# A change to a kernel

A Trainium2 kernel in Tile. Each change is traced through the code before it is run; then its result is given, and at the end why.

## The inputs

From the reference program:

~~~python
D_MODEL = 1024
BATCH = 1
SEQ = 256
DEPTH = 2
GRID_W = 64
CTX_LEN = 256
NORM_EPS = 1e-6
MLA_HEADS = 8
MLA_Q_RANK = 256
MLA_KV_RANK = 128
MLA_NOPE = 64
MLA_ROPE = 32
MLA_V = 64
MLA_WIDTH = MLA_HEADS * MLA_V
ROPE_BASE = 10000.0
Q_BLOCK = 128
POOL_WINDOWS = (2, 4, 8, 16)
POOL_WIDTH = 512
POOL_GROUP = POOL_WIDTH // len(POOL_WINDOWS)
GLA_HEADS = 4
GLA_DK = 64
GLA_DV = 128
GLA_KW = GLA_HEADS * GLA_DK
GLA_WIDTH = GLA_HEADS * GLA_DV
GLA_GATE_RANK = 16
GLA_TAU = 16.0
GLA_CHUNK = 64
N_BRANCH = 3
IN_NAMES = ('mla_q', 'mla_kv', 'mla_kr', 'mla_gate', 'pool_x', 'pool_gate',
            'gla_q', 'gla_k', 'gla_v', 'gla_af', 'gla_ab', 'gla_gate', 'merge')
IN_SIZES = (MLA_Q_RANK, MLA_KV_RANK, MLA_ROPE, MLA_WIDTH, POOL_WIDTH, POOL_WIDTH,
            GLA_KW, GLA_KW, GLA_WIDTH, GLA_GATE_RANK, GLA_GATE_RANK, GLA_WIDTH, N_BRANCH * D_MODEL)
D_IN = sum(IN_SIZES)
DEPTH_2 = 1
RWKV_WIDTH = D_MODEL // 2
RWKV_HEAD = 64
DECAY_RANK = 64
AAA_RANK = 64
def setup_inputs(seed=0):
    out = dict(first_inputs(seed))
    for name, value in second_inputs(seed + 1).items():
        if name != "x":
            out[name + "_2"] = value
    return out
def setup_inputs(seed=0):
    import zlib
    import numpy as np
    out = dict(_drawn_inputs(seed))
    spreads = {}
    factors = {'mla_q_norm': 8.0,
     'mla_kv_norm': 4.345,
     'gla_af_b': 3.654,
     'gla_ab_b': 3.695,
     'b_gate_2': 8.0,
     'rwkv_w2_2': 8.0,
     'rwkv_lnx_b_2': 4.798,
     's5_a_re_2': 200.0,
     's5_b_glu_2': 8.0,
     'ffn_conv_b_2': 3.582,
     's5_a_im_2': 36.768,
     's5_b_re_2': 50.632,
     's5_b_im_2': 51.384,
     's5_c_re_2': 50.936,
     's5_c_im_2': 50.888,
     's5_log_step_2': 39.232}
    for name, (base, spread) in spreads.items():
        noise = np.random.default_rng([zlib.crc32(name.encode()), seed]).standard_normal(out[name].shape)
        drawn = base * np.exp(spread * noise) if base else spread * noise
        out[name] = jnp.asarray(drawn.astype(out[name].dtype))
    for name, factor in factors.items():
        out[name] = (out[name] * factor).astype(out[name].dtype)
    return out
~~~

## The kernel

This version passes the check below. Parts that the changes do not touch are left out, as marked.

~~~python
from collections import deque
from contextlib import ExitStack
import numpy as np
import concourse.bass as bass
import concourse.tile as tile
from concourse import mybir
F32 = mybir.dt.float32
F32R = mybir.dt.float32r
I32 = mybir.dt.int32
U8 = mybir.dt.uint8
AF = mybir.ActivationFunctionType
ALU = mybir.AluOpType
AX = mybir.AxisListType.X
P = 128
# ... lines 15 to 99 left out
CH = 64
def _constants2():
# ... lines 102 to 105 left out
    tt = i % CH
    up = (tt[:, None] < t[None]).astype(np.float32)
# ... lines 108 to 139 left out
def host_unit(inp, key):
    kind = key[0]
    if kind == "mod":
        _, l, ch, half = key
        w = inp["mod_w"][l][half * 512:(half + 1) * 512, ch * 512:(ch + 1) * 512]
        return np.ascontiguousarray(w.reshape(4, P, 512).transpose(1, 0, 2)).reshape(P, UNIT)
    if kind == "win":
        _, l, a, b = key
        w = inp["w_in"][l]
        return _fill([_w_tile(_win_cols(w, *t), slice(None)) for t in (a, b) if t])
    if kind == "glav":
        _, l, half = key
# ... lines 152 to 163 left out
    if kind == "br":
        _, l, b, j = key
        w = inp[("w_branch_mla", "w_branch_pool", "w_branch_gla")[b]][l]
        return _fill([_w_tile(w, slice(P * i, P * (i + 1))) for i in range(j, j + 4)])
    if kind == "wo":
        _, l, j = key
# ... lines 170 to 215 left out
def block2_vectors(inp):
    g = lambda n: np.asarray(inp[n + "_2"])[0]
    v = Layout()
    for a, n in (("mpre", "norm_mix_pre"), ("mpost", "norm_mix_post"), ("fpre", "norm_ffn_pre"),
# ... lines 220 to 242 left out
class Col:
    def __init__(self, ap, slot, state):
        self.ap, self.slot, self.state = ap, slot, state
class Arena:
    def __init__(self, pool, n):
        self.pool, self.n = pool, n
        self.free = deque(range(n))
        self.slot, self.halves = {}, deque()
        self.low, self.count = n, 0
    def get(self, dt=F32):
        i = self.free.popleft()
        self.low = min(self.low, len(self.free))
        t = self.pool.tile([P, 512], dt, tag=f"s{i}", name=f"s{i}_{self.count}")
        self.count += 1
        self.slot[id(t)] = (i, t)
        return t
    def put(self, *ts):
        for t in ts:
            self.free.append(self.slot.pop(id(t))[0])
    def cols(self, n):
        if n == 512:
            t = self.get()
            return Col(t, t, None)
        if not self.halves:
            t = self.get()
            self.halves += [Col(t[:, 0:256], t, 0), Col(t[:, 256:512], t, 1)]
        return self.halves.popleft()
    def drop(self, *cs):
        for c in cs:
            if c.state is None:
                self.put(c.slot)
                continue
            mate = next((m for m in self.halves if m.slot is c.slot), None)
            if mate is not None:
                self.halves.remove(mate)
                self.put(c.slot)
            else:
                self.halves.append(c)
class B:
    def __init__(self, tc, ap, lay, ctx):
        self.tc, self.nc, self.ap, self.lay = tc, tc.nc, ap, lay
        self.order = []
        e = ctx.enter_context
        self.cp = e(tc.tile_pool(name="cp", bufs=1))
# ... lines 287 to 289 left out
        self.sm = e(tc.tile_pool(name="sm", bufs=4))
# ... lines 291 to 293 left out
        self.pmm = e(tc.tile_pool(name="pmm", bufs=4, space=bass.MemoryType.PSUM))
        self.pa = e(tc.tile_pool(name="pa", bufs=2, space=bass.MemoryType.PSUM))
        self.pb = e(tc.tile_pool(name="pb", bufs=2, space=bass.MemoryType.PSUM))
        self.S = Arena(e(tc.tile_pool(name="ar", bufs=1)), NSLOT)
        self.nlo, self.lo_every = 0, 4
# ... lines 299 to 303 left out
        self.vecs, self.mod = {}, {}
# ... lines 305 to 317 left out
    def _v(self, key, name, i):
        o, n = self.lay[key].at[name]
        t = self.vecs[key]
        return t[:, o:o + n] if i is None else t[:, o + i:o + i + 1]
    def unit(self, key):
        i = len(self.order)
        self.order.append(key)
        t = self.raw.tile([P, UNIT], F32, tag="raw", name=f"raw{i}")
        self.nc.sync.dma_start(t, self.ap["wts"][i])
        return t
    def unit_slots(self, key, n=4):
        i = len(self.order)
        self.order.append(key)
        ts = [self.S.get() for _ in range(n)]
# ... lines 332 to 342 stand in the diff
    def split_act(self, hi, lo, src):
        self.nc.scalar.copy(hi, src)
        self.nc.vector.tensor_sub(lo, src, hi)
    def mm3(self, ps, w, xs, cols, off=0, m=P, start=True, stop=True):
        hi, lo = w
        n, last = 0, 3 * len(xs) - 1
        for k, (xh, xl) in enumerate(xs):
            a, b = hi[:, off + k * m:off + (k + 1) * m], lo[:, off + k * m:off + (k + 1) * m]
            for u, v in ((a, xh), (a, xl), (b, xh)):
                self.nc.tensor.matmul(ps, u, v[:, cols], start=start and n == 0, stop=stop and n == last)
                n += 1
    def after(self, ts, value):
        c = self.sm.tile([P, 1], F32, tag="after", name="after")
        for i, t in enumerate(ts):
# ... lines 357 to 360 left out
    def token_sums(self, ps, c0, *accs, f=None):
        n = accs[0].shape[-1] // P
        f = self.ones[:, 0:1] if f is None else f
        for t in range(n):
            for i, a in enumerate(accs):
# ... lines 366 to 368 left out
    def bcast(self, r, n, pool):
        pb = pool.tile([P, 512], F32, tag="p", name="ps_rb")
        for i in range(n):
            self.nc.tensor.transpose(pb[:, i * P:(i + 1) * P], r[:, i:i + 1].broadcast_to((P, P)), self.ident)
        return pb
# ... lines 374 to 378 left out
        ps = pool.tile([P, 512], F32, tag="p", name="ps_ss")
        n = self.token_sums(ps, 0, acc)
        return self.bcast(self.rstd_cols(ps[:, :n], n, dim), n, pool)
    def rsqrt(self, m, n):
# ... lines 383 to 385 left out
        u = self.sm.tile([P, 16], F32, tag="u", name="u")[:, :n]
        nc.vector.tensor_scalar(r.bitcast(I32), m.bitcast(I32), -0.5, 1597463007.0, ALU.mult, ALU.add)
        nc.vector.tensor_mul(t, r, r)
        nc.vector.tensor_mul(t, t, m)
        nc.vector.scalar_tensor_tensor(r, t, -3.0, r, ALU.add, ALU.mult)
        nc.vector.tensor_mul(t, r, r)
# ... lines 392 to 398 stand in the diff
        n = ps.shape[-1]
        k = len(st["out"])
        if k == 0:
            st["acc"] = [S.cols(n) for _ in range(3 if nxt else 1)]
        terms = [S.cols(n) if k else a for a in st["acc"]]
        nc.scalar.activation(terms[0].ap, ps, AF.Square)
        o_ = S.cols(n)
        for i in range(n // 256):
            c = slice(256 * i, 256 * i + 256)
            if k == 7:
                nc.vector.tensor_scalar(o_.ap[:, c], ps[:, c], gain(k, i), None, ALU.mult)
            else:
                nc.scalar.mul(o_.ap[:, c], ps[:, c], gain(k, i))
        if nxt:
            for i in range(n // 256):
                c = slice(256 * i, 256 * i + 256)
                nc.vector.tensor_mul(terms[1].ap[:, c], o_.ap[:, c], xs[i][k])
            nc.scalar.activation(terms[2].ap, o_.ap, AF.Square)
        if k == 7:
            st["last"] = terms
        elif k:
            for e, a, t in zip((nc.vector, nc.gpsimd, nc.gpsimd), st["acc"], terms):
                e.tensor_add(a.ap, a.ap, t.ap)
            S.drop(*terms)
        st["out"].append(o_)
    def boundary(self, st, A, n, nxt=True):
        nc = self.nc
        sums = [(a.ap, t.ap) for a, t in zip(st["acc"], st["last"])]
        ps = self.pa.tile([P, 512], F32, tag="p", name="ps_ss")
        self.token_sums(ps, 0, *sums[0], f=self.c("mean"))
        m = self.sm.tile([P, 16], F32, tag="m", name="m")[:, :n]
        nc.vector.tensor_scalar(m, ps[:, :n], EPS, None, ALU.add)
        r = self.rsqrt(m, n)
        pr = self.bcast(r, n, self.pa)
        if not nxt:
            self.S.drop(*st["acc"], *st["last"])
            return pr, None, None
        ps = self.pb.tile([P, 512], F32, tag="p", name="ps_ss")
        self.token_sums(ps, 0, *sums[1], f=self.c("mean2"))
        self.token_sums(ps, n, *sums[2], f=self.c("mean"))
        self.S.drop(*st["acc"], *st["last"])
        t = self.sm.tile([P, 16], F32, tag="bt", name="bt")[:, :n]
        new = self.sm.tile([P, 16], F32, tag="bA", name="bA")[:, :n]
        nc.vector.tensor_mul(t, r, ps[:, n:2 * n])
        nc.vector.tensor_add(t, t, ps[:, :n])
        nc.vector.tensor_mul(t, t, r)
        nc.vector.tensor_add(new, A, t)
        pr2 = self.bcast(self.rsqrt(new, n), n, self.pb)
        return pr, pr2, new
def weave(chain, nc_, filler, nf):
    done = i = 0
    for _ in chain:
        i += 1
        while done * nc_ < i * nf and next(filler, 1) is None:
            done += 1
    for _ in filler:
        done += 1
    LOG.append(("weave", i, done))
def mix(a, c):
    for _ in a:
        next(c, None)
        yield
    for _ in c:
        yield
def mod_chunk(b, l, ch):
    nc = b.nc
    v = b.vec(f"l{l}")
    if l not in b.mod:
        b.mod[l] = [b.cp.tile([P, 8, 2], F32, name=f"{n}{l}") for n in ("shift", "G", "GP")]
    out = b.mod[l][ch // 2][:, 4 * (ch % 2):4 * (ch % 2) + 4]
    ps = b.pmm.tile([P, 512], F32, tag="p", name="pmod")
    for half in range(2):
        w = b.unit(("mod", l, ch, half))
# ... lines 472 to 475 left out
    nc.scalar.copy(t, ps)
    for q in range(4):
        nc.tensor.matmul(ps[:, 2 * q:2 * q + 2], t[:, q * P:(q + 1) * P], b.c("sel2"), start=True, stop=True)
    b.S.put(t)
    col = lambda n, o: v(n)[:, o:o + 4].unsqueeze(2).broadcast_to((P, 4, 2))
    nc.vector.tensor_tensor(out, ps[:, :8].rearrange("p (a c) -> p a c", c=2), col("modb", 4 * ch), ALU.add)
    if ch // 2 == 1:
        nc.vector.tensor_scalar(out, out, 1.0, None, ALU.add)
# ... lines 484 to 514 stand in the diff
    ALLC, XC = slice(0, 512), slice(256, 512)
    QC = ALLC if full else XC
    seqs = (0, 1) if full else (1,)
    q0 = 0 if full else 256
    NQ = 512 - q0
    v = b.vec(f"l{l}")
    if st is None:
        for ch in (0, 2):
            mod_chunk(b, l, ch)
        load_x(b, xs)
        ps = b.pa.tile([P, 512], F32, tag="p", name="ps_ss")
        for s_ in range(2):
            acc, t = S.cols(256), S.cols(256)
            for k in range(8):
                nc.scalar.activation((t if k else acc).ap, xs[s_][k], AF.Square)
                if k:
                    nc.vector.tensor_add(acc.ap, acc.ap, t.ap)
            b.token_sums(ps, 2 * s_, acc.ap, f=b.c("mean"))
            S.drop(acc, t)
        A = b.sm.tile([P, 16], F32, tag="bA", name="bA")[:, :4]
        nc.vector.tensor_scalar(A, ps[:, :4], EPS, None, ALU.add)
# ... lines 536 to 565 stand in the diff
        return ps
    def win_pair(a, c, cols_a, cols_c):
        u = b.unit(("win", l, a, c))
        for i, (tt, cols) in enumerate(((a, cols_a), (c, cols_c))):
            w = b.split(u[:, i * 1024:(i + 1) * 1024], 1024)
            yield column(w, f"z{l}_{tt[0]}{tt[1]}", cols)
    def win2(name, t, cols):
        return win_pair((name, t), (name, t + 1), cols, cols)
    misc = S.get()
    nc.scalar.copy(misc, pss[0])
    zkv, skv = S.get(), S.get()
    nc.scalar.activation(zkv, pss[1], AF.Identity, bias=b.c("zero"), scale=v("kvn", 0))
    nc.scalar.activation(skv, pss[1], AF.Square)
# ... lines 579 to 588 stand in the diff
        nc.scalar.activation(a[:, QC], ps[:, QC], AF.Identity, bias=b.c("zero"), scale=v("qn", i))
        nc.scalar.activation(s[:, QC], ps[:, QC], AF.Square)
        zq.append(a)
        sq.append(s)
    uq = b.unit_slots(("uq", l))
    ukv = b.unit_slots(("ukv", l))
    poolw = ukv[3]
    def mla_prep():
# ... lines 597 to 600 left out
        nc.vector.tensor_add(sq[0][:, QC], sq[0][:, QC], sq[1][:, QC])
        rq = b.rstd(sq[0][:, QC], 256, b.pb)
        qtab = S.get()
        nc.vector.tensor_mul(qtab[:, QC], b.c("rope")[:, QC], rq[:, :512 - q0])
# ... lines 605 to 608 left out
        ps = b.pa.tile([P, 512], F32, tag="p", name="pkr")
# ... lines 610 to 612 left out
        nc.scalar.copy(kr, ps)
        vt = []
        for t in range(4):
# ... lines 616 to 618 left out
            nc.scalar.copy(s, ps)
# ... lines 620 to 623 left out
    def head_scores(hd, qtab, kr):
        ps = b.pa.tile([P, 512], F32, tag="p", name="pq")
        for k in range(2):
            o = (hd % 2) * 256 + k * P
            nc.tensor.matmul(ps[:, QC], uq[hd // 2][:, o:o + P], zq[k][:, QC], start=k == 0, stop=k == 1)
        qh = S.get()
        nc.vector.tensor_mul(qh[:, QC], ps[:, QC], qtab[:, QC])
        ps = b.pa.tile([P, 512], F32, tag="p", name="pk")
# ... lines 632 to 640 left out
        pr = {}
        for sq_ in seqs:
            nk = 512 if sq_ else 256
            for qt in range(2):
# ... lines 645 to 650 left out
                p = S.cols(nk)
                nc.scalar.activation(p.ap, ps[:, :nk], AF.Exp, bias=mx[:, 0:1], scale=MLA_SCALE, accum_out=mx[:, 1:2])
                nc.vector.reciprocal(mx[:, 1:2], mx[:, 1:2])
                nc.vector.tensor_scalar(p.ap, p.ap, mx[:, 1:2], None, ALU.mult)
                pr[sq_, qt] = p
        S.put(qh, kh)
        return pr
    def head_values(hd, pr, vt, py):
        rows = slice(64 * (hd % 2), 64 * (hd % 2) + 64)
        for sq_ in seqs:
            nk = 512 if sq_ else 256
            for kp in range(nk // 256):
                ps = b.pa.tile([P, 512], F32, tag="p", name="ptr")
                for kk in range(2):
                    for qt in range(2):
                        o = (2 * kp + kk) * P
                        nc.tensor.transpose(ps[:, kk * 256 + qt * P:kk * 256 + (qt + 1) * P],
                                            pr[sq_, qt].ap[:, o:o + P], b.ident)
                pt = S.get()
                nc.scalar.copy(pt, ps)
# ... lines 671 to 675 left out
            S.drop(pr[sq_, 0], pr[sq_, 1])
    def silu2(ps):
        g = S.cols(NQ)
        nc.scalar.activation(g.ap, ps[:, QC], AF.Tanh, scale=0.5)
        nc.vector.scalar_tensor_tensor(g.ap, g.ap, 1.0, ps[:, QC], ALU.add, ALU.mult)
        return g
    def finish(y):
        hi, lo = S.get(F32R), S.get(F32R)
        b.split_act(hi[:, QC], lo[:, QC], y.ap)
        S.drop(y)
        return hi, lo
    ymla, mgate = [], []
    def mla_gates():
        for p2 in range(2):
            for ps in win2("mla_gate", 2 * p2, QC):
                mgate.append(silu2(ps))
                yield
    def mla_chain():
# ... lines 694 to 696 left out
        py = None
        def values(hd, pr):
            nonlocal py
            if hd % 2 == 0:
                py = b.pb.tile([P, 512], F32, tag="p", name="py")
            head_values(hd, pr, vt, py)
            if hd % 2:
                g = mgate[hd // 2]
                nc.vector.scalar_tensor_tensor(g.ap, py[:, QC], 0.5, g.ap, ALU.mult, ALU.mult)
                ymla.append(finish(g))
        for hd in range(8):
            pr = head_scores(hd, qtab, kr)
# ... lines 709 to 743 left out
        nc.vector.tensor_scalar(psh, v("ps"), 0.5, None, ALU.mult)
# ... lines 745 to 779 left out
    def gla_cols():
        for ps in win2("gla_q", 0, QC):
# ... lines 782 to 785 left out
        gv.extend(S.get() for _ in range(4))
        for half in range(2):
            u = b.unit(("glav", l, half))
            ws = [b.split(u[:, i * 1024:(i + 1) * 1024], 1024) for i in range(2)]
            for t in range(4):
# ... lines 791 to 799 left out
                nc.scalar.copy(gv[t][:, half * 256:half * 256 + 256], ps[:, :256])
                if t % 2:
                    yield
    def gla_decay():
# ... lines 804 to 815 left out
        for e in es:
            nc.scalar.activation(e, e, AF.Ln, bias=one)
        for e, a in zip(es, la):
# ... lines 819 to 821 left out
    def gla_head(hd):
        rows = slice(64 * (hd % 2), 64 * (hd % 2) + 64)
        qs, ks = q2[hd // 2], k2[hd // 2]
        U, Rr = la[hd], S.get()
        tot = b.sm.tile([P, 2], F32, tag="tot", name="tot")
        for s_ in range(2):
            c = slice(256 * s_, 256 * s_ + 256)
# ... lines 829 to 833 left out
        nc.scalar.copy(R3[:, :, 1:256], U3[:, :, 0:255])
        nc.vector.tensor_copy(U[64:128], Rr[64:128])
        yield
        bias = b.sm.tile([P, 2], F32, tag="bias", name="bias")
        nc.vector.tensor_mul(bias[:, 0:1], tot[:, 0:1], b.c("sgn")[:, 1:2])
        nc.vector.tensor_mul(bias[:, 1:2], tot[:, 1:2], b.c("sgn")[:, 3:4])
        ek = S.get()
        nc.scalar.activation(ek[:, 0:256], U[:, 0:256], AF.Exp, bias=bias[:, 0:1], scale=b.c("sgn")[:, 0:1])
        nc.scalar.activation(ek[:, 256:512], U[:, 256:512], AF.Exp, bias=bias[:, 1:2], scale=b.c("sgn")[:, 2:3])
        for d in range(2):
            o = slice(64 * d, 64 * d + 64)
            eng = nc.gpsimd if o == rows else nc.vector
            eng.tensor_mul(ek[o, 0:256], ek[o, 0:256], ks[rows, 0:256])
            eng.tensor_mul(ek[o, 256:512], ek[o, 256:512], qs[rows, 256:512])
        ps = b.pb.tile([P, 512], F32, tag="p", name="pst")
        for t in range(2):
            nc.tensor.transpose(ps[:, t * P:(t + 1) * P], ek[:, t * P:(t + 1) * P], b.ident)
        nc.scalar.copy(ek[:, 0:256], ps[:, 0:256])
        for t in range(2):
            nc.tensor.matmul(ps[:, 256:384], ek[:, t * P:(t + 1) * P], gv[t][:, hd * P:(hd + 1) * P],
                             start=t == 0, stop=t == 1)
        nc.scalar.copy(ek[:, 0:P], ps[:, 256:384])
        yield
        A, Ao = S.get(), S.get()
        pd = b.pb.tile([P, 512], F32, tag="p", name="pd")
        tiles = [t for t in range(4) if t // 2 in seqs]
        lo = tiles[0] * P
# ... lines 861 to 863 left out
        nc.scalar.mul(A[:, lo:], pd[:, lo:], 2.0)
# ... lines 865 to 867 left out
        for lv in range(8):
# ... lines 869 to 877 left out
            Z, K_ = b.zb[b.nz % 3], b.kz[b.nz % 3]
# ... lines 879 to 886 left out
            ps = b.pb.tile([P, 512], F32, tag="p", name="plv")
# ... lines 888 to 891 left out
            if lv < 7:
                mk = b.mask[:, lv * P:(lv + 1) * P].unsqueeze(1).broadcast_to((P, n // P, P))
                nc.vector.copy_predicated(A[:, lo:].rearrange("p (t i) -> p t i", i=P), mk,
                                          ps[:, lo:].rearrange("p (t i) -> p t i", i=P))
            else:
                nc.scalar.copy(Ao[:, lo:], ps[:, lo:])
            yield
        po = b.pb.tile([P, 512], F32, tag="p", name="po")
        for t in tiles:
            c = slice(t * P, (t + 1) * P)
            hv = slice(hd * P, (hd + 1) * P)
            nc.tensor.matmul(po[:, c], gv[t][:, hv], A[:, c], start=True, stop=False)
            nc.tensor.matmul(po[:, c], gv[t ^ 1][:, hv], Ao[:, c], start=False, stop=t < 2)
            if t >= 2:
                nc.tensor.matmul(po[:, c], ek[:, 0:P], ek[:, c], start=False, stop=True)
        S.put(A, Ao, U, Rr, ek)
        o_, s_ = S.cols(NQ), S.cols(NQ)
        nc.scalar.activation(s_.ap, po[:, QC], AF.Square)
        nc.scalar.mul(o_.ap, po[:, QC], v("gn", 0))
        r_ = b.rstd(s_.ap, P, b.pb)
        nc.vector.tensor_mul(o_.ap, o_.ap, r_[:, :NQ])
        S.drop(s_)
        yield
        return o_
# ... lines 916 to 927 stand in the diff
                o_ = outs[2 * p2 + i]
                nc.vector.scalar_tensor_tensor(g.ap, o_.ap, 0.5, g.ap, ALU.mult, ALU.mult)
                S.drop(o_)
                ygla.append(g)
    def cat(*gens):
        for g in gens:
# ... lines 934 to 941 left out
    if full:
        masks()
    def mods():
        for ll, ch in [(l, 4), (l, 5)] + [(1, ch) for ch in (0, 2, 1, 3) if full]:
            mod_chunk(b, ll, ch)
            yield
    weave(mla_chain(), 20, cat(mla_gates(), mods(), gla_cols()), 16 if full else 12)
    weave(gla_chain(), 48, cat(merge(0, ymla), pooling(), merge(1, ypool)), 24)
    if full:
        b.lo_every = 1 << 30
        weave(s5_prepare(b), 19, merge(2, ygla), 8)
        b.lo_every = 4
    else:
        for _ in merge(2, ygla):
            pass
    for t in h:
        S.put(*t)
    merged = []
    for j in range(8):
        hi, lo = S.get(F32R), S.get(F32R)
        nc.scalar.mul(hi[:, QC], mg[j].ap, 0.5)
        nc.vector.scalar_tensor_tensor(lo[:, QC], mg[j].ap, 0.5, hi[:, QC], ALU.mult, ALU.subtract)
# ... lines 964 to 982 stand in the diff
        xs[s_] = []
        for k2 in range(4):
            t = b.slot[s_][k2]
            b.nc.sync.dma_start(t, b.ap["xc"][s_, k2])
            xs[s_] += [t[:, 0:256], t[:, 256:512]]
def first_block(b):
    nc = b.nc
    th = b.S.get()
    tv = th[:, :256].rearrange("p (k c) -> p k c", c=32)
    nc.sync.dma_start(b.sc, b.ap["cc"])
    nc.scalar.activation(tv, b.sc, AF.Tanh, scale=0.5)
# ... lines 994 to 1009 stand in the diff
    nc = b.nc
    t = lambda nm: b.sm.tile([P, 16], F32, tag=nm, name=nm)[:, :n]
    k, r, p, x0 = t("ex_k"), t("ex_r"), t("ex_p"), t("ex_x")
    ki = b.sm.tile([P, 16], I32, tag="ex_i", name="ex_i")[:, :n]
    nc.vector.tensor_scalar(x0, x, -87.0, 88.0, ALU.max, ALU.min)
    nc.vector.tensor_scalar(k, x0, 1.4426950408889634, MAGIC, ALU.mult, ALU.add)
# ... lines 1016 to 1027 left out
def s5_prepare(b):
    v = b.vec("b2")
    nc, S = b.nc, b.S
# ... lines 1031 to 1062 left out
    for t in (sn, cs):
        nc.scalar.activation(t, t, AF.Sin, bias=zero, scale=6.283184)
# ... lines 1065 to 1085 left out
    tt = [S.get() for _ in range(2)]
# ... lines 1087 to 1091 left out
    nc.vector.tensor_tensor(w3(tt[0]), w3(cci), kib, ALU.mult)
    nc.vector.tensor_sub(cre, cre, tt[0])
    nc.vector.tensor_tensor(w3(cimn), w3(ccr), kib, ALU.mult)
    nc.vector.tensor_tensor(w3(tt[1]), w3(cci), krb, ALU.mult)
    nc.vector.tensor_add(cimn, cimn, tt[1])
    nc.vector.tensor_scalar(cimn, cimn, -1.0, None, ALU.mult)
    cren = tt[0]
    nc.vector.tensor_scalar(cren, cre, -1.0, None, ALU.mult)
    S.put(tt[1], ccr, cci)
    b.s5 = {"rho": rho, "w": [], "tab": []}
    for i, t in enumerate((cre, cren, cimn)):
# ... lines 1103 to 1108 left out
    ring = [(S.get(), S.get()) for _ in range(2)]
# ... lines 1110 to 1127 left out
def second_block(b, xs, st, A):
    nc = b.nc
    X = xs[1]
    C = slice(0, 256)
    S = b.S
    v = b.vec("b2")
    def pairs(h):
        return [(a, c) for a, c, _ in h]
    def halves():
        r_ = S.get(F32R)
        return r_[:, 0:256], r_[:, 256:512], r_
    def column(w, name):
        ps = b.pmm.tile([P, 512], F32, tag="p", name=name)
        b.mm3(ps[:, C], w, hp, C)
        return ps
    def win(*ts):
        u = b.unit(("win2", *ts))
# ... lines 1145 to 1168 stand in the diff
    def c2(name, i=0, n=None):
        o, w = lay.at[name]
        n = w if n is None else n
        o += i
        s_ = o // 512
        assert (o + n - 1) // 512 == s_, name
        return cslots[s_][:, o - s_ * 512:o - s_ * 512 + n]
# ... lines 1176 to 1180 left out
    for o_, n in ((hw0, "w0"), (ha0, "a0"), (ka2, "ka"), (hbg, "bg"), (hbglu, "bglu")):
        nc.vector.tensor_scalar(o_, v(n), 0.5, None, ALU.mult)
    nc.vector.tensor_scalar(oka, v("ka"), -0.5, 1.0, ALU.mult, ALU.add)
    def shifted(i, ps):
        t = S.cols(256)
# ... lines 1186 to 1189 left out
    def s5_chain():
        sbr, sbi = b.unit_slots(("s5b",), 2)
        s5w = [S.get() for _ in range(3)]
        for i, t in enumerate(s5w):
# ... lines 1194 to 1196 left out
        for i in range(16):
            tab = S.get()
            nc.sync.dma_start(tab, b.s5["tab"][i])
            if i % 4 == 0:
                py = b.pmm.tile([P, 512], F32, tag="p", name="py5")
            rows = slice(32 * (i % 4), 32 * (i % 4) + 32)
            bc = slice((i // 4) * P, (i // 4 + 1) * P)
            ps = b.pmm.tile([P, 512], F32, tag="p", name="bu")
# ... lines 1205 to 1221 left out
            for n, (w_, x_) in enumerate(((cre, t1[:, 0:256]), (cren, t1[:, 256:512]), (cimn, t2[:, 0:256]),
# ... lines 1223 to 1238 left out
        for q in range(4):
            w = b.split(wg[:, q * 512:(q + 1) * 512], 512)
            ps = b.pmm.tile([P, 512], F32, tag="p", name="glu")
            b.mm3(ps[:, C], w, pairs(ysp), C)
            th = S.cols(256)
            nc.scalar.activation(th.ap, ps[:, C], AF.Tanh, bias=hbglu[:, q:q + 1], scale=0.5)
# ... lines 1245 to 1249 left out
            S.drop(th)
            o5.append((hi, lo, r_))
        S.drop(*us)
        S.put(*[t[2] for t in ysp])
    p = {t: shifted(t, ps) for t, ps in zip(order[:3], pss)}
    p[order[3]] = shifted(order[3], column(b.split(rest, 1024), "y"))
    for i in range(4, 14, 2):
        for t, ps in zip(order[i:i + 2], win(*order[i:i + 2])):
            p[t] = shifted(t, ps)
    us = []
    def s5_cols():
        for i in range(0, 4, 2):
            for ps in win(14 + i, 15 + i):
                t = S.cols(256)
                nc.scalar.copy(t.ap, ps[:, C])
# ... lines 1265 to 1267 left out
    def rwkv_chain():
# ... lines 1269 to 1275 left out
        for q in range(4):
            kk_, sq = S.cols(256), S.cols(256)
# ... lines 1278 to 1282 left out
            S.drop(sq)
# ... lines 1284 to 1347 left out
        for nm, src in (("b", BT), ("k", KT), ("v", VT)):
# ... lines 1349 to 1357 left out
        G = {}
# ... lines 1359 to 1418 left out
        for Lm, _, X_ in Ys:
# ... lines 1420 to 1437 left out
        for c in range(4):
# ... lines 1439 to 1465 left out
            for hd in range(8):
# ... lines 1467 to 1470 left out
                nc.tensor.matmul(pyo[rows, qc], U[rr, hc], G[hd][rr, g0:g0 + CH], start=False, stop=True)
            yc = lambda q: ys[q].ap[:, t0:t0 + CH]
            for q in range(4):
                nc.scalar.copy(yc(q), pyo[:, q * 64:q * 64 + 64])
# ... lines 1475 to 1491 left out
        S.put(M, *W, *Ys, *[G[i] for i in range(8)], *AR, *tok.values())
        nk = b.pa.tile([P, 512], F32, tag="p", name="nk2")
        for q in range(4):
            ps = b.pb.tile([P, 512], F32, tag="p", name="pmean")
            nc.tensor.matmul(ps[:, C], c2("bmean"), ys[q].ap, start=True, stop=True)
            nc.vector.tensor_sub(ys[q].ap, ys[q].ap, ps[:, C])
            sq = S.cols(256)
# ... lines 1499 to 1502 left out
            S.drop(sq)
# ... lines 1504 to 1508 left out
        for q in range(4):
            hb = head_bcast(rnk, q)
            pg = b.pb.tile([P, 512], F32, tag="p", name="pg")
# ... lines 1512 to 1518 left out
            S.drop(ys[q], bonus[q])
# ... lines 1520 to 1522 left out
        S.drop(p[12], p[13])
# ... lines 1524 to 1526 left out
    def merge_gates(br):
        for j in range(0, 8, 2):
            for i, ps in enumerate(win(18 + 8 * br + j, 19 + 8 * br + j)):
                k = 8 * br + j + i
                th = S.cols(256)
                nc.scalar.activation(th.ap, ps[:, C], AF.Tanh, bias=hbg[:, k:k + 1], scale=0.5)
                gates.append(th)
                yield
    def merge(br, y):
        g = None if gates else merge_gates(br)
        for j in range(0, 8, 2):
            if j % 4 == 0:
                bu = b.unit(("br2", br, j))
            for i in range(2):
                if g:
                    next(g)
                jj = j + i
                th = gates.pop(0)
                w = b.split(bu[:, (jj % 4) * 512:(jj % 4 + 1) * 512], 512)
                pb_ = b.pmm.tile([P, 512], F32, tag="p", name="pbr")
                b.mm3(pb_[:, C], w, pairs(y), C)
                nc.vector.scalar_tensor_tensor(th.ap, th.ap, 1.0, pb_[:, C], ALU.add, ALU.mult)
                if mg[jj] is None:
                    mg[jj] = th
                else:
                    nc.vector.tensor_add(mg[jj].ap, mg[jj].ap, th.ap)
                    S.drop(th)
# ... lines 1554 to 1558 left out
    def merge1():
        held = gates[:]
        del gates[:]
        yield from merge(1, o5)
        gates.extend(held)
    def spread():
        g = merge_gates(0)
        for i, _ in enumerate(s5_chain()):
            if i % 2:
                next(g, None)
            yield
    weave(rwkv_chain(), 38, cat(s5_cols, spread, merge1), 29)
    for _ in merge(0, yr):
        pass
    S.put(*[t[2] for t in h])
    merged = []
    for j in range(8):
        r_ = S.get(F32R)
        hi, lo = r_[:, 0:256], r_[:, 256:512]
        nc.scalar.mul(hi, mg[j].ap, 0.5)
        nc.vector.scalar_tensor_tensor(lo, mg[j].ap, 0.5, hi, ALU.mult, ALU.subtract)
        merged.append((hi, lo, r_))
        S.drop(mg[j])
    st = {"out": []}
    for j in range(0, 8, 2):
        u = b.unit(("wo2", j))
        for i in range(2):
            w = b.split(u[:, i * 1024:(i + 1) * 1024], 1024)
            ps = b.pmm.tile([P, 512], F32, tag="p", name="pwo2")
# ... lines 1588 to 1594 stand in the diff
    for j in range(nf):
        zs = []
        if j > 1:
            u = b.unit(("up", j))
        for i in range(2):
            if j < 2 and 2 * j + i < 3:
                ps = pss[2 * j + i]
            else:
                ps = column(b.split(rest if j == 1 else u[:, i * 1024:(i + 1) * 1024], 1024), "pup")
            col = j + i * nf
            z = S.cols(256)
            nc.scalar.activation(z.ap, ps[:, C], AF.Identity, bias=v("cb", col), scale=v("cw", 2 * 2 * nf + col))
# ... lines 1607 to 1612 left out
        hi, lo = r_[:, 0:256], r_[:, 256:512]
        b.split_act(hi, lo, zs[0].ap)
        S.drop(*zs)
        f.append((hi, lo, r_))
    S.put(*[t[2] for t in h])
    st = {"out": []}
    n = 0
    ps = None
    for un in range(11):
        u = b.unit(("down", un))
        for i in range(2):
            hi, lo = b.split(u[:, i * 1024:(i + 1) * 1024], 1024)
            for k8 in range(8):
                k = n % nf
                if k == 0:
                    ps = b.pmm.tile([P, 512], F32, tag="p", name="pdn")
                b.mm3(ps[:, C], (hi, lo), pairs(f[k:k + 1]), C, off=k8 * P, start=k == 0, stop=k == nf - 1)
                if k == nf - 1:
                    b.collect(st, ps[:, C], lambda k, i: v("fpost", k), [X], nxt=False)
                n += 1
    S.put(*[t[2] for t in f])
    pr, _, _ = b.boundary(st, A, 2, nxt=False)
    rs = S.cols(256)
    nc.scalar.copy(rs.ap, pr[:, C])
    for k in range(8):
        o_ = st["out"][k]
        if k % 3 == 2:
            nc.gpsimd.tensor_mul(o_.ap, o_.ap, rs.ap)
            nc.gpsimd.tensor_add(o_.ap, o_.ap, X[k])
        else:
            nc.vector.tensor_mul(o_.ap, o_.ap, pr[:, C])
            nc.vector.tensor_add(o_.ap, o_.ap, X[k])
        nc.sync.dma_start(b.ap["out"][k], o_.ap)
    S.drop(*st["out"], rs)
def build(tc, ap, lay):
    with ExitStack() as ctx:
# ... lines 1649 to 1655 stand in the diff
NU = {"first": 2 * (12 + 24 + 2 + 2 + 6 + 4), "second": 4 + 7 + 2 + 8 + 1 + 4 + 4 + 22 + 11}
def host_inputs(inp):
    inp = {k: np.asarray(a) for k, a in inp.items()}
    xc = np.stack([inp["ctx"][0].T, inp["x"][0].T]).reshape(2, 4, 2, P, L)
    arrays = {"xc": np.ascontiguousarray(xc.transpose(0, 1, 3, 2, 4)).reshape(2, 4, P, 2 * L)}
    cc = np.zeros((P, 8, 32), np.float32)
    cc[:, :, 0] = inp["c_ctx"].reshape(8, P).T
# ... lines 1663 to 1674 left out
def make(inp, n_units):
# ... lines 1676 to 1681 left out
    with tile.TileContext(nc) as tc:
        b = build(tc, ap, lay)
        assert len(b.order) == n_units, len(b.order)
    arrays["wts"] = np.stack([host_unit(inp, k) for k in b.order])
# ... lines 1686 to 1691 left out
~~~

## The check

Each version is built for the chip and then run in the instruction-level simulator with its race detector on. The run must end, and the outputs must be finite and agree with the reference within bounds. A version can fail by a data race, a semaphore race, a deadlock, NaN or inf, wrong values, a read of memory that it has not written, or a refusal by the build. The simulator fills memory that was never written with NaN and refuses most reads of bytes that still belong to an earlier tile. Tile gives a tile its slot at its first write; tiles of one tag take their slots in the order in which the code first writes them, while other ready work may be reordered; a deadlock over slots is found when the kernel is built.

## Change 1, to the kernel above

~~~diff
--- before.py
+++ after.py
@@ -332,11 +332,11 @@
         for j, t in enumerate(ts):
             self.nc.sync.dma_start(t, self.ap["wts"][i, :, j * 512:(j + 1) * 512])
         return ts
-    def split(self, src, n):
+    def split(self, src, n, pool=False):
         hi = self.whp.tile([P, 1024], F32R, tag="wh", name=f"wh{self.nlo}")
         lo = self.wlp.tile([P, 1024], F32R, tag="wl", name=f"wl{self.nlo}")
         self.nc.scalar.copy(hi[:, :n], src)
-        eng = self.nc.gpsimd if self.nlo % self.lo_every == self.lo_every - 1 else self.nc.vector
+        eng = self.nc.gpsimd if pool or self.nlo % self.lo_every == self.lo_every - 1 else self.nc.vector
         eng.tensor_sub(lo[:, :n], src, hi[:, :n])
         self.nlo += 1
         return hi, lo
@@ -392,7 +392,7 @@
         nc.vector.tensor_mul(t, t, m)
         nc.vector.tensor_scalar(u, t, -0.375 / 32, 1.25 / 8, ALU.mult, ALU.add)
         nc.vector.tensor_mul(u, u, t)
-        nc.vector.scalar_tensor_tensor(r, u, -0.9375, r, ALU.add, ALU.mult)
+        self.chain_end = nc.vector.scalar_tensor_tensor(r, u, -0.9375, r, ALU.add, ALU.mult)
         return r
     def collect(self, st, ps, gain, xs, nxt=True):
         nc, S = self.nc, self.S
@@ -484,31 +484,41 @@
         nc.vector.tensor_tensor(out, out, col("pre", 4 * (ch - 2)), ALU.mult)
     elif ch // 2 == 2:
         nc.vector.tensor_tensor(out, out, col("post", 4 * (ch - 4)), ALU.mult)
-def build_h(b, k, xs, seqs, gain, shift, pr2, hi, lo):
+def build_h(b, k, xs, seqs, gain, shift, pr2, hi_, lo_):
     nc = b.nc
     for i, s_ in enumerate(seqs):
         c = slice(256 * i, 256 * i + 256)
+        hi, lo = (hi_[:, c], lo_[:, c])
         u = b.S.cols(256)
         nc.vector.scalar_tensor_tensor(u.ap, xs[s_][k], gain(k, s_), pr2[:, c], ALU.mult, ALU.mult)
         if shift is None:
-            nc.scalar.copy(hi[:, c], u.ap)
-            nc.vector.tensor_sub(lo[:, c], u.ap, hi[:, c])
+            nc.scalar.copy(hi, u.ap)
+            nc.vector.tensor_sub(lo, u.ap, hi)
         else:
-            nc.scalar.activation(hi[:, c], u.ap, AF.Identity, bias=shift(k, s_))
-            nc.vector.scalar_tensor_tensor(lo[:, c], u.ap, shift(k, s_), hi[:, c], ALU.add, ALU.subtract)
+            nc.scalar.activation(hi, u.ap, AF.Identity, bias=shift(k, s_))
+            nc.vector.scalar_tensor_tensor(lo, u.ap, shift(k, s_), hi, ALU.add, ALU.subtract)
         b.S.drop(u)
-def update_x(b, k, st, xs, seqs, pr, rs):
+def update_x(b, k, st, xs, s_, pr, rs):
     nc = b.nc
     o_ = st["out"][k]
-    for i, s_ in enumerate(seqs):
-        c = slice(256 * i, 256 * i + 256)
-        if rs is not None and i == 0:
-            nc.gpsimd.tensor_mul(o_.ap[:, c], o_.ap[:, c], rs.ap)
-            nc.gpsimd.tensor_add(xs[s_][k], xs[s_][k], o_.ap[:, c])
-        else:
-            nc.vector.tensor_mul(o_.ap[:, c], o_.ap[:, c], pr[:, c])
-            nc.vector.tensor_add(xs[s_][k], xs[s_][k], o_.ap[:, c])
+    if rs is not None and (k < 2 or k % 2):
+        nc.gpsimd.tensor_mul(o_.ap, o_.ap, rs.ap)
+        nc.gpsimd.tensor_add(xs[s_][k], xs[s_][k], o_.ap)
+    else:
+        with b.tc.issue_after(b.chain_end.ins):
+            nc.vector.tensor_mul(o_.ap, o_.ap, pr[:, 0:256])
+            nc.vector.tensor_add(xs[s_][k], xs[s_][k], o_.ap)
     b.S.drop(o_)
+def enter(b, st, xs, s_, A, h, gain, shift):
+    pr, pr2, new = b.boundary(st, A, 2)
+    rs = b.S.cols(256)
+    b.nc.scalar.copy(rs.ap, pr[:, 0:256])
+    for k in range(8):
+        update_x(b, k, st, xs, s_, pr, rs)
+        build_h(b, k, xs, (s_,), gain, shift, pr2, *h(k))
+        if k == 7:
+            b.S.drop(rs)
+        yield new
 def trunk(b, l, xs, st, A):
     nc, S = b.nc, b.S
     full = l == 0
@@ -536,30 +546,35 @@
         pr2 = b.bcast(b.rsqrt(A, 4), 4, b.pb)
         for ch in (1, 3):
             mod_chunk(b, l, ch)
-    else:
-        pr, pr2, A = b.boundary(st, A, 4)
-        rs = S.cols(256)
-        nc.scalar.copy(rs.ap, pr[:, 0:256])
     shift, G = b.mod[l][0], b.mod[l][1]
-    h = []
+    gain_, shift_ = (lambda k, s_: G[:, k, s_:s_ + 1]), (lambda k, s_: shift[:, k, s_:s_ + 1])
     ws, pss = [], []
     for a, c in ((("misc", 0), ("kv", 0)), (("gla_k", 0), ("gla_k", 1))):
         u = b.unit(("win", l, a, c))
         for i, tt in enumerate((a, c)):
-            if len(ws) < 3:
-                ws.append(b.split(u[:, i * 1024:(i + 1) * 1024], 1024))
-                pss.append(b.pmm.tile([P, 512], F32, tag="p", name=f"z{l}_{tt[0]}{tt[1]}"))
-    for k in range(8):
-        if st is not None:
-            update_x(b, k, st, xs, (0, 1), pr, rs)
-        hi, lo = S.get(F32R), S.get(F32R)
-        build_h(b, k, xs, (0, 1), lambda k, s_: G[:, k, s_:s_ + 1], lambda k, s_: shift[:, k, s_:s_ + 1], pr2, hi, lo)
-        h.append((hi, lo))
+            ws.append(b.split(u[:, i * 1024:(i + 1) * 1024], 1024, pool=st is not None))
+            pss.append((b.pb if tt[1] else b.pmm).tile([P, 512], F32, tag="p", name=f"z{l}_{tt[0]}{tt[1]}"))
+    if st is None:
+        h = []
+        for k in range(8):
+            h.append((S.get(F32R), S.get(F32R)))
+            build_h(b, k, xs, (0, 1), gain_, shift_, pr2, *h[k])
+            for w, ps in zip(ws, pss):
+                b.mm3(ps, w, h[k:], ALLC, off=k * P, start=k == 0, stop=k == 7)
+        S.put(*b.slot[0])
+    else:
+        h, st = st
+        xpart = enter(b, st, xs, 1, A[:, 2:4], lambda k: [t[:, XC] for t in h[k]], gain_, shift_)
+        A = next(xpart)
         for w, ps in zip(ws, pss):
-            b.mm3(ps, w, h[k:], ALLC, off=k * P, start=k == 0, stop=k == 7)
-    if st is not None:
-        S.drop(rs)
-    S.put(*b.slot[0])
+            b.mm3(ps[:, 0:256], w, h, slice(0, 256))
+        for k in range(8):
+            if k:
+                next(xpart)
+            for w, ps in zip(ws, pss):
+                b.mm3(ps[:, XC], w, h[k:k + 1], XC, off=k * P, start=k == 0, stop=k == 7)
+        for _ in xpart:
+            pass
     def column(w, name, cols):
         ps = b.pmm.tile([P, 512], F32, tag="p", name=name)
         b.mm3(ps[:, cols], w, h, cols)
@@ -579,10 +594,8 @@
     q2, k2, gv, la = [], [], [], []
     k2.append(S.get())
     nc.scalar.copy(k2[0], pss[2])
-    w = b.split(u[:, 1024:2048], 1024)
-    ps = column(w, f"z{l}_gla_k1", ALLC)
     k2.append(S.get())
-    nc.scalar.copy(k2[1], ps)
+    nc.scalar.copy(k2[1], pss[3])
     zq, sq = [], []
     for i, ps in enumerate(win2("q", 0, QC)):
         a, s = S.get(), S.get()
@@ -916,12 +929,15 @@
     ygla = []
     def gla_chain():
         gla_decay()
+        b.kz, b.zb = [S.get() for _ in range(3)], [S.get() for _ in range(3)]
+        for t in (*b.kz, *b.zb):
+            nc.gpsimd.memset(t, 0.0)
         yield
         outs = []
         for p2 in range(2):
             for i in range(2):
                 outs.append((yield from gla_head(2 * p2 + i)))
-        S.put(*q2, *k2, *gv)
+        S.put(*q2, *k2, *gv, *b.kz, *b.zb)
         for p2 in range(2):
             for i, ps in enumerate(win2("gla_gate", 2 * p2, QC)):
                 g = silu2(ps)
@@ -964,19 +980,45 @@
         merged.append((hi, lo))
         S.drop(mg[j])
     GP = b.mod[l][2]
-    st = {"out": []}
+    outs = [{"out": []} for _ in seqs]
+    def take(i, ps):
+        b.collect(outs[i], ps, lambda k, _: GP[:, k, seqs[i]:seqs[i] + 1], [xs[seqs[i]]])
+    held = []
     for j in range(0, 8, 2):
         u = b.unit(("wo", l, j))
         for i in range(2):
             w = b.split(u[:, i * 1024:(i + 1) * 1024], 1024)
             ps = b.pmm.tile([P, 512], F32, tag="p", name="pwo")
-            b.mm3(ps[:, QC], w, merged, QC)
             if full and j + i == 0:
                 load_x(b, xs)
-            b.collect(st, ps[:, QC], lambda k, i: GP[:, k, seqs[i]:seqs[i] + 1], [xs[s_] for s_ in seqs])
+            if full and j > 2:
+                b.mm3(ps[:, 0:256], w, merged, slice(0, 256))
+                take(0, ps[:, 0:256])
+                held.append(w)
+                continue
+            b.mm3(ps[:, QC], w, merged, QC)
+            for n, s_ in enumerate(seqs):
+                take(n, ps[:, 256 * s_:256 * s_ + 256])
+    if not full:
+        for t in merged:
+            S.put(*t)
+        return outs[0], A
+    nG, nsh = b.mod[1][1], b.mod[1][0]
+    nh = [(S.get(F32R), S.get(F32R)) for _ in range(8)]
+    ctx = enter(b, outs[0], xs, 0, A[:, 0:2], lambda k: [t[:, 0:256] for t in nh[k]],
+                lambda k, s_: nG[:, k, s_:s_ + 1], lambda k, s_: nsh[:, k, s_:s_ + 1])
+    for w in held:
+        next(ctx)
+        ps = b.pmm.tile([P, 512], F32, tag="p", name="pwo")
+        b.mm3(ps[:, XC], w, merged, XC)
+        take(1, ps[:, XC])
+        next(ctx)
+    for _ in ctx:
+        pass
+    S.put(*b.slot[0])
     for t in merged:
         S.put(*t)
-    return st, A
+    return (nh, outs[1]), A
 def load_x(b, xs):
     b.slot = [[b.S.get() for _ in range(4)], b.xt]
     for s_ in range(2):
@@ -994,16 +1036,11 @@
     nc.vector.scalar_tensor_tensor(tv, tv, 1.0, b.sc, ALU.add, ALU.mult)
     nc.vector.tensor_scalar(b.sc, tv, 0.5, None, ALU.mult)
     b.S.put(th)
-    b.kz = [b.S.get() for _ in range(3)]
     b.nz = 0
-    b.zb = [b.S.get() for _ in range(3)]
-    for t in (*b.kz, *b.zb):
-        nc.gpsimd.memset(t, 0.0)
     xs = [None, None]
     st = A = None
     for l in range(2):
         st, A = trunk(b, l, xs, st, A)
-    b.S.put(*b.kz, *b.zb)
     return xs, st, A
 MAGIC = 12582912.0
 def exp_exact(b, x, n):
@@ -1145,24 +1182,23 @@
         for i, t in enumerate(ts):
             w = b.split(u[:, i * 1024:(i + 1) * 1024], 1024)
             yield column(w, f"y{t}")
-    def enter(st, g, keys):
+    def enter2(st, g, keys):
         h, ws, pss = [], [], []
-        pr, pr2, new = b.boundary(st, A, 2)
         for key in keys:
             u = b.unit(key)
             for i in range(2):
                 if len(ws) < 3:
-                    ws.append(b.split(u[:, i * 1024:(i + 1) * 1024], 1024))
+                    ws.append(b.split(u[:, i * 1024:(i + 1) * 1024], 1024, pool=True))
                     pss.append(b.pmm.tile([P, 512], F32, tag="p", name="pen"))
-        for k in range(8):
-            update_x(b, k, st, xs, (1,), pr, None)
+        def tile_(k):
             h.append(halves())
-            build_h(b, k, xs, (1,), lambda k, s_: v(g, k), None, pr2, h[k][0], h[k][1])
+            return h[k][0:2]
+        for k, new in enumerate(enter(b, st, xs, 1, A, tile_, lambda k, s_: v(g, k), None)):
             for w, ps in zip(ws, pss):
                 b.mm3(ps[:, C], w, pairs(h[k:]), C, off=k * P, start=k == 0, stop=k == 7)
         return h, new, pss, u[:, 1024:2048]
     order = [12, 13, 4, 5, 6, 7, 0, 1, 2, 3, 8, 9, 10, 11]
-    h, A, pss, rest = enter(st, "mpre", [("win2", *order[0:2]), ("win2", *order[2:4])])
+    h, A, pss, rest = enter2(st, "mpre", [("win2", *order[0:2]), ("win2", *order[2:4])])
     hp = pairs(h)
     cslots = b.unit_slots(("c2",), 3)
     lay = b.lay["const2"]
@@ -1588,7 +1624,7 @@
             b.mm3(ps[:, C], w, pairs(merged), C)
             b.collect(st, ps[:, C], lambda k, i: v("mpost", k), [X])
     S.put(*[t[2] for t in merged])
-    h, A, pss, rest = enter(st, "fpre", [("up", 0), ("up", 1)])
+    h, A, pss, rest = enter2(st, "fpre", [("up", 0), ("up", 1)])
     hp = pairs(h)
     f = []
     nf = FF // P
@@ -1649,7 +1685,7 @@
         b = B(tc, ap, lay, ctx)
         assert ONLY is None
         xs, st, A = first_block(b)
-        second_block(b, xs, st, A[:, 2:4])
+        second_block(b, xs, st, A)
         LOG.append((b.S.low, len(b.S.free)))
         return b
 ONLY = None
~~~

### Trace

**Step 1. The hunks.**
- `split`: a `pool` flag sends the `lo` subtraction to GpSimd (tags `wh`, `wl`, SBUF).
- `rsqrt`: stores its last VectorE instruction as `chain_end`.
- `build_h`: takes views `hi_`, `lo_` and slices them locally.
- `update_x`: one sequence per call; GpSimd with `rs` for k<2 or odd k, otherwise VectorE under `issue_after`.
- `enter`: new generator of `boundary` with n=2, `rs`, `update_x` and `build_h`; touches `pa`, `pb`, `sm` tags `bA`, `m`, `bt`.
- `trunk` entry: four splits and four PSUM tiles, not three; the tile with `tt[1]` = 1 comes from `pb`; layer 1 accumulates columns 0:256, then 256:512.
- `gla_k1` is copied from `pss[3]`.
- `gla_chain`: `kz`, `zb` are taken, zeroed and returned per layer.
- `wo` loop: per-sequence `outs`; four splits are `held`; 16 `nh` tiles; the context `enter` is interleaved.
- `first_block`: the `kz`/`zb` set-up leaves.
- `enter2`: uses `enter`, splits on GpSimd.
- `build`: passes `A` whole.

**Step 2. GpSimd operands.** The `pool` subtraction reads `src` (a `raw` tile) and `hi`, writes F32R `lo`; all are SBUF, so the engine's lack of a PSUM port is not met. In `update_x` the GpSimd branch reads `rs.ap`, an arena half filled by `b.nc.scalar.copy(rs.ap, pr[:, 0:256])`; `pr` itself is read only in the VectorE branch, as its single PSUM input. `o_.ap` is now always 256 wide, since `take` hands `collect` 256-column views, and matches `rs`.

**Step 3. Shapes in `build_h`.** With `seqs=(s_,)`, i=0 and c=0:256. For the layer 1 entry `hi_` is `t[:, XC]`, so `hi_[:, 0:256]` is columns 256:512 of `nh[k]`; for the context part it is columns 0:256. `pr2[:, 0:256]` is fully written by `bcast` with n=2. Each half of `nh[k]` has a writer: `ctx` runs to k=7 in layer 0, before `b.mm3(ps[:, 0:256], w, h, slice(0, 256))` reads all eight.

**Step 4. Which `A` reaches each boundary?** Layer 0 has `A` of 4 columns. `ctx` gets `A[:, 0:2]`; its `new` is discarded, and layer 1 has `seqs = (1,)`, so no later context boundary needs it. Layer 1 gets `A[:, 2:4]`, and `A = next(xpart)` becomes 2 columns, which `second_block` takes whole. Tag `bA` (bufs=4): the original, the context `new`, the layer 1 `new`, two in the second block. The fifth needs one of the earlier four released, and the first's last read is in the layer 1 entry. Closed.

**Step 5. Two groups in one bank at the layer 1 entry?** Each `ps` gets 24 matmuls into 0:256, start on n=0, stop on n=23. Then k=0 starts a group in 256:512. The Trainium skill, PSUM — Partial Sum Buffer, states that a start clears bits over the bank but not data. The first group is complete by then, as matmuls finish in program order, and nothing more accumulates into 0:256. The four groups of the k loop sit in four banks. `h[k:k + 1]` with `off=k * P` gives weight columns 0:128 at k=0, 896:1024 at k=7. The sums are intact.

**Step 6. `pb` slots (2) at the layer 1 entry.** `tt` is (misc,0), (kv,0), (gla_k,0), (gla_k,1): three tiles in `pmm` (4 slots), `pss[3]` in `pb`. First writes in code order: `ps_ss` (slot a), `pr2` (slot b), then `pss[3]`. `ps_ss` is last read by `nc.vector.tensor_add(t, t, ps[:, :n])` inside `boundary`, so slot a frees for `pss[3]` while `pr2` lives to k=7. In layer 0 `pb` holds only `pr2` and `pss[3]`. `pss[3]` is released by `nc.scalar.copy(k2[1], pss[3])`. No cycle.

**Step 7. `pa`, `pb`, `pmm` in the `wo` tail.** j=0,2 run both sequences; j=4,6 run the context only and hold `w`. `outs[0]` gets 8 entries before `ctx` begins, so `st["last"]` exists. `outs[1]` gets k=0..3, then 4..7 from `held` in column order; `gain(k, i)` and `xs[i][k]` follow k = `len(st["out"])`. `ctx` yields 8 times, and 4×2 `next` calls consume exactly 8. `pr` and `pr2` hold one slot each; the tail writes only `pmm` tiles, each released by `take`.

**Step 8. Four weight splits live at once.** The entry loop interleaves all four `ws` per k, and `held` keeps four until the tail; both have four of `wh` and of `wl` live in code order. The old code had three. The `bufs` of `whp` and `wlp` are in lines left out. With three, the fourth held split would wait for the tail matmuls of the first, whose `pmm` tile comes behind the fourth's own context tile in the tag's first-write order. The printed lines neither show nor exclude this.

**Step 9. Arena count.** The tail of layer 0 holds 16 `merged`, 16 `nh`, 4 context slots, and about 14 half-based slots for outputs, sums and terms; six `kz`/`zb` slots have been returned by then. `NSLOT` is not printed, so the total cannot be compared. In `gla_chain` the six are live as before. Context slots: layer 0 puts them after the entry, `load_x` retakes them, the tail puts them again; layer 1 has no put. Every put has a get. In layer 1 `S.put(*t)` over `h` finds whole `nh` tiles.

**Step 10. `kz`, `zb`.** They are fresh tiles, fully written by `memset` before `gla_head` indexes `b.zb[b.nz % 3]`. `b.nz = 0` stays in `first_block`. The removed block carried no wait; Tile orders memset and readers. Layer 1 starts from zeros instead of layer 0's leftovers.

**Step 11. `issue_after(b.chain_end.ins)`.** The body of `enter` runs at the first `next`, so `boundary` sets `chain_end`: the second `rsqrt`, the one feeding `pr2`. No `rsqrt` is traced between the yields (only `mm3`, `take`), so the edge always points to an earlier instruction. That chain reads `r`, `A` and `pb` sums, never `o_` after the update, so the edge adds no cycle. The in-place `tensor_add(xs[s_][k], …)` follows `collect`'s read of `xs[i][k]` by a tracked write-after-read. The context update touches `xs[0]`, the interleaved `take(1, …)` reads `xs[1]`.

**Step 12. `enter2`.** The GpSimd splits are traced before `boundary`, and what they read comes only from a DMA and a ScalarE copy. `tile_` appends `h[k]` before the yield, so `pairs(h[k:])` has one element. `new` survives the loop. `load_x` moved ahead of the first matmul only, still before `take`. The unit count is unchanged, as the fourth split reuses `u`.

**Step 13. Forecast.** No printed line yields a fault. The riskiest new access is the start into `ps[:, XC]` of a bank already holding the context sum, closed by the finished group of `b.mm3(ps[:, 0:256], w, h, slice(0, 256))`. Open risks lie in unprinted sizes: `wh`/`wl` slots (a deadlock at build), then `NSLOT` (refusal). A pass is expected.

Verdict before the run: it passes the check (chance of passing: 66 in 100).

### Result

The version passed the check.

## Why change 1 passed

A near version read memory that it had not written, or went out of bounds:

~~~text
RuntimeError: Attempt to read data for sbuf tensor s46_328_4988 (id: 671) accessed memory that's potentially conflicting with
  - s46_270_3992 (line 255, 
~~~

From that version to this one:

~~~diff
--- before.py
+++ after.py
@@ -573,5 +573,5 @@
                 next(xpart)
             for w, ps in zip(ws, pss):
-                b.mm3(ps[:, XC], w, h[k:], XC, off=k * P, start=k == 0, stop=k == 7)
+                b.mm3(ps[:, XC], w, h[k:k + 1], XC, off=k * P, start=k == 0, stop=k == 7)
         for _ in xpart:
             pass
~~~

The most exposed place is the layer 1 entry. There `h` is the list `nh`, whose eight pairs all exist from layer 0. Only their columns 0:256 are written, by `ctx`. Columns 256:512 are written one pair per `next(xpart)`. `mm3` reads every pair of the list it is given, so the slice must hold only the pair just built, and `h[k:k + 1]` ensures that.

The near version passes `h[k:]`. At k=0, after `A = next(xpart)`, it reads `XC` of `h[1]` to `h[7]`, which no instruction has yet written under those names. The deciding rule comes from the check and the message: most reads of bytes that still belong to an earlier tile are refused, and this matmul read is one of them. `s46_328_4988` is likely an `nh` tile, and `s46_270_3992` the previous owner of slot s46; the message names neither role.

`h[k:]` also stands in the passing kernel, in the `st is None` branch and in `enter2`. There `h.append` adds one entry per trip, so the slice has one element.

From the code alone (not run on a chip), the near version would also add 8+7+…+1 = 36 blocks instead of 8, of which 28 read stale bytes.

The trace in hindsight. The forecast was right, though the riskiest access was misplaced. Step 13 named the shared-bank start. Step 5 quoted `h[k:k + 1]` only for its weight columns, not as the guard against unwritten `XC` halves; step 3 ordered the write against the read only for the context half. Steps 3, 5, 6 and 7 carried the forecast.

Step 9 overcounts: "about 14 half-based slots". At the `nh` allocation there are 8+3+3 halves for `outs[0]` and 4+3 for `outs[1]`, which is 21 halves, 11 slots when packed.

Steps 8 and 9 rested on unprinted `bufs` and `NSLOT`; the pass shows both suffice. Step 10 rested on left-out uses of `kz` and `zb`.

To carry over. When a change replaces a list that grows by `append` with one allocated in full and filled in stages, recount every open slice such as `h[k:]`. Check that each tile it now covers has those columns written before the read.
